# A change to a kernel

A Trainium2 kernel in raw Bass. Each change is traced through the code before it is run; then its result is given, and at the end why.

## The inputs

From the reference program:

~~~python
D_MODEL = 1024
BATCH = 1
SEQ = 256
DEPTH = 2
MIX_WIDTH = D_MODEL
GDN_HEADS = 4
GDN_HEAD_DIM = 128
GDN_WIDTH = GDN_HEADS * GDN_HEAD_DIM
GDN_CONV = 4
GDN_CHUNK = 64
NSA_HEADS = 8
NSA_KV_HEADS = 2
NSA_HEAD_DIM = 64
NSA_WIDTH = NSA_HEADS * NSA_HEAD_DIM
NSA_KV_WIDTH = NSA_KV_HEADS * NSA_HEAD_DIM
CMP_LEN = 32
CMP_STRIDE = 16
CMP_HIDDEN = 2 * NSA_HEAD_DIM
SEL_BLOCK = 64
N_SELECT = 16
WINDOW = 512
Q_BLOCK = 128
ROPE_THETA = 500000.0
ROT_DIM = NSA_HEAD_DIM // 4
D_FF = 2816
N_ADA = 9
NORM_EPS = 1e-6
IN_SIZES = (3 * GDN_WIDTH, GDN_WIDTH, GDN_HEADS, GDN_HEADS,
            NSA_WIDTH, NSA_KV_WIDTH, NSA_KV_WIDTH, NSA_KV_WIDTH,
            NSA_KV_WIDTH, NSA_KV_WIDTH, NSA_KV_WIDTH, 3 * NSA_HEADS)
IN_WIDTH = sum(IN_SIZES)
N_MIXERS = 2
N_META = 16
BLOCK = 128
EPS = 1e-6
NEG_INF = -1e30
FOX_HEADS = 16
FOX_HEAD_DIM = D_MODEL // FOX_HEADS
FOX_IN = 3 * D_MODEL + FOX_HEADS
FOX_FORGET_BIAS = 2.0
HG_HEADS = 8
HG_KEY_DIM = 128
N_GROUPS = 4
TOP_K = 2
def setup_inputs(seed=0):
    out = dict(first_inputs(seed))
    for name, value in second_inputs(seed + 1).items():
        if name != "x":
            out[name + "_2"] = value
    return out
def setup_inputs(seed=0):
    import zlib
    import numpy as np
    out = dict(_drawn_inputs(seed))
    spreads = {}
    factors = {'norm_g': 2.789,
     'gdn_norm_g': 5.031,
     'cmp_pe_k': 4.696,
     'nsa_norm_g': 4.081,
     'fox_norm_2': 3.613,
     'fox_b_f_2': 2.75,
     'fox_q_norm_2': 4.021,
     'fox_k_norm_2': 7.068,
     'hg_norm_2': 3.996,
     'hg_b_f_2': 64.0,
     'hg_lb_logits_2': 2.976,
     'hg_o_norm_2': 14.468,
     'moe_b_grp_2': 23.765,
     'moe_b_rt_2': 16.221,
     'moe_norm_2': 6.003}
    for name, (base, spread) in spreads.items():
        noise = np.random.default_rng([zlib.crc32(name.encode()), seed]).standard_normal(out[name].shape)
        drawn = base * np.exp(spread * noise) if base else spread * noise
        out[name] = jnp.asarray(drawn.astype(out[name].dtype))
    for name, factor in factors.items():
        out[name] = (out[name] * factor).astype(out[name].dtype)
    return out
~~~

## The kernel

This version passes the check below. Parts that the changes do not touch are left out, as marked.

~~~python
from contextlib import ExitStack
import numpy as np
import concourse.bass as bass
from concourse import mybir
P = 128
D = 1024
KC = D // P
T1 = 256
META = 16
T2 = T1 + META
DEPTH = 2
NADA = 9 * D // P
# ... lines 13 to 15 left out
NE = 32
W = 64
SLOTS = 2 * T2
GROUPS, PER_GROUP = 4, 8
# ... lines 20 to 24 left out
RING = 8
COLS = 256
SLAB = KC * COLS
NEG = -1e30
KT2 = ((0, META), (META, P), (META + P, P))
# ... lines 30 to 32 left out
HI_RING = 6
I32 = mybir.dt.int32
U32 = mybir.dt.uint32
ALU = mybir.AluOpType
ACT = mybir.ActivationFunctionType
X_AXIS = mybir.AxisListType.X
def layout(items):
    at, out = 0, {}
    for name, width in items:
        out[name] = (at, width)
        at += width
# ... lines 44 to 50 stand in the diff
                    ("moe_g", 2 * KC), ("a_log", DEPTH * GH), ("dt", DEPTH * GH), ("moe_b", DEPTH * 36),
                    ("fox_bf_row", FOXH), ("w2k", DEPTH * 64), ("w2v", DEPTH * 64), ("pek", DEPTH * 16),
                    ("pev", DEPTH * 16), ("wf", KC * FOXH), ("wr", DEPTH * KC * 36)])
# ... lines 54 to 60 left out
    for at, layer, first in (((0, 0), 0, ADA_PART), ((0, 1), 1, 0), ((1, 0), 1, ADA_PART)):
# ... lines 62 to 71 left out
    for st in stages:
# ... lines 73 to 139 left out
        for i, slab in ((1, 11), (2, 12)):
# ... lines 141 to 155 left out
    jobs, read, n = [], [], {"act": 0, "dve": 0}
    for st in stages:
# ... lines 158 to 166 left out
    for st in stages:
# ... lines 168 to 173 left out
        elif st[0] in ("mix", "fox", "hg"):
# ... lines 175 to 187 left out
    part = lambda w, i, at=0: rows(w[:, at + i * COLS:at + (i + 1) * COLS], KC)
# ... lines 189 to 239 left out
    return np.ascontiguousarray(np.concatenate([parts[n] for n in VEC], axis=1))
def const_pack():
# ... lines 242 to 255 left out
    out["levT"] = np.concatenate([m.T for m in lev], axis=1)
    out["cneg"] = np.concatenate([np.where(16 * np.arange(NCMP)[None] + 31 <= t0 + q, 0.0, NEG) for t0, _ in KT1], axis=1)
    d = r % 64
# ... lines 259 to 264 stand in the diff
    return np.ascontiguousarray(np.concatenate([np.asarray(out[n], np.float32) for n in CONST], axis=1))
# ... lines 266 to 283 left out
        assert key not in seen, key
# ... lines 285 to 287 left out
def build(nc, ap, stages, marks):
    plan = slab_plan(stages)
    free = releases(plan)
    with ExitStack() as ctx:
# ... lines 292 to 311 left out
        arena, arena_parts = twice("arena", [P, 21640])
        ps = ctx.enter_context(nc.psum_tensor("ps", [P, 8, 512], F32))
        col = lambda name, i=0, n=1: vec[:, VEC[name][0] + i:VEC[name][0] + i + n]
        cst = lambda name, i=0, n=P: const[:, CONST[name][0] + i:CONST[name][0] + i + n]
        ident, ones, upper = cst("ident"), cst("ones"), cst("upper")
        eps = cst("eps", 0, 1)
        def view(at, *shape, whole=arena):
            n = int(np.prod(shape))
            v = whole[:, at:at + n]
            if len(shape) == 1:
                return v
            names = "abcd"[:len(shape)]
            return v.rearrange(f"p ({' '.join(names)}) -> p {' '.join(names)}", **dict(zip(names, shape)))
        s = {n: sem(n) for n in (
            "consts", "x_in", "pos_in", "cond_ready", "table_ready", "act_chain", "dve_chain",
            "sq_ready", "ss_ready", "rstd_ready", "h_mul", "h_ready", "ada_rows", "ada_acc", "ada_chain", "ada_col", "w_hi", "w_lo",
            "h_hi", "h_lo",
            "up_done", "silu_done", "hid_done", "y_done", "y_added", "proj_done", "proj_act",
# ... lines 330 to 336 stand in the diff
            eng.wait_ge(slot_loaded[i % RING], 16 * (i // RING + 1))
# ... lines 338 to 363 left out
        def stepper(engine, l=None, path="sparse"):
            eng = {"pe": nc.tensor, "act": nc.scalar, "dve": nc.vector}[engine]
            name = (lambda e: e + "_step") if l is None else (lambda e: f"{path}_{e}{l}")
            def mark(ins, *key):
                marks.put(name(engine), key)
                ins.then_inc(s[name(engine)], 1)
            def await_(other, *key):
                eng.wait_ge(s[name(other)], marks.value(name(other), key))
            return mark, await_
        jobs, job_read = job_table(stages)
        written = x_written(stages)
        bank = lambda i, n=512: ps[:, i, 0:n]
        xs = lambda n: x[:, :, T2 - n:T2]
        QI, QO, ZS, NQK, VC, KC2, VT, SMALL = 0, 3108, 6180, 7204, 8996, 9252, 10276, 10788
        UU, PPP, LO = 0, 1024, 2048
        KCMP, HC, VCMP, CB = SMALL + 264, 11108, 11168, 11296
        VB, KBE, KD, DECT, LL, QE, TT, OT, NW, STATE, VN = (11300, 12324, 13348, 14372, 15396, 16420, 17444, 18468,
# ... lines 381 to 396 left out
        before = lambda q, e: sum(j[4] == e for j in jobs[:job_at[q]])
# ... lines 398 to 421 left out
        RT, GT, GTT, GSEL, GBC = 0, 480, 576, 848, 1392
# ... lines 423 to 428 stand in the diff
        def up_at(e, k, hh):
# ... lines 430 to 435 left out
        part = lambda at, *shape: view(at, *shape, whole=arena_parts)
# ... lines 437 to 471 left out
        def _(pe):
# ... lines 473 to 743 left out
            def hg_scan(q):
# ... lines 745 to 793 left out
                for c in range(HGH):
                    await_("act", q, "hosq", c // 4)
# ... lines 796 to 846 stand in the diff
                ysb, ge = view(YSB, 2, 512), view(GE, 2, T2)
                def up_part(e, k):
                    if k == 0:
                        await2("act", "xe", e)
                        if e >= 2:
                            await2("dve", "hte", e - 2)
# ... lines 853 to 867 left out
                def down_part(e):
                    await2("dve", "hide", e)
                    if e:
                        await2("act", "ysb", e - 1)
                    for hh in range(2):
                        slab_here(pe, slab + down_at(e, hh))
                        wt = slab_view(slab + down_at(e, hh), 2)
                        for j in range(2):
                            for dh in range(2):
                                mm = nc.tensor.matmul(ps[W * dh:W * dh + W, 3, :], hide[:, e % 2, j, W * hh:W * hh + W],
                                                      wt[:, j, 512 * dh:512 * dh + 512], start=(hh == 0 and j == 0),
# ... lines 879 to 884 stand in the diff
# ... lines 885 to 887 left out
                        for dh in range(2):
                            rows64 = slice(W * dh, W * dh + W)
# ... lines 890 to 915 stand in the diff
                def up(k):
                    ex, hh = divmod(k, 2)
# ... lines 918 to 935 left out
                def down(k):
# ... lines 937 to 941 left out
                    for d in range(KC):
# ... lines 943 to 947 left out
                        mm.then_inc(s[f"d_y{l}" if d < KC - 1 else "xd"], 1)
# ... lines 949 to 954 left out
                def step(k):
                    if k + 1 < steps:
                        if (k + 1) % 2 == 0:
# ... lines 958 to 965 stand in the diff
# ... lines 966 to 969 left out
                with pe.Fori(0, steps // 8 - 2) as it:
# ... lines 971 to 973 left out
# ... lines 974 to 982 stand in the diff
                    dense_pe(q, l, slab)
                with pe.Else():
                    sparse_pe(q, l, slab)
            summed = [0] * (len(stages) + 1)
            norms_before = [sum(r[0] != "ada" for r in stages[:q]) for q in range(len(stages) + 1)]
            def ss_pair(q, pair):
                n, nb = norm_of(stages[q])[0], norms_before[q]
                pe.wait_ge(s["sq_ready"], 4 * nb + pair + 1)
# ... lines 991 to 1058 left out
            for q, st in enumerate(stages):
# ... lines 1060 to 1130 left out
                elif st[0] == "hg":
# ... lines 1132 to 1135 left out
                    await_("dve", q, "y_hg")
# ... lines 1137 to 1144 stand in the diff
            chain = [0]
            trip = [None]
            def w(name, value, per_trip):
                act.wait_ge(s[name], value if trip[0] is None else trip[0] * per_trip + value)
# ... lines 1149 to 1152 left out
            def split_hi(i):
                m = split_at[i]
                slab_here(act, i)
                if m >= HI_RING:
                    name, value = free[split_slabs[m - HI_RING]]
# ... lines 1158 to 1256 left out
                def copy(n):
                    br, i, j = units[n]
                    _, _, vv, tiles, keys = attn_operands(st, br, i, j)
                    qn = tiles[i][1]
                    await_("pe", q, "turn", n)
                    if n >= 2:
                        await_("pe", q, "pv", n - 2)
                    for e in range(2):
                        c = 0
                        if vv[e][0][1] < P:
                            kn = vv[e][0][1]
                            ins = nc.scalar.copy(pt[0:kn, n % 2, e, 0:qn], ps[0:kn, 4 + e, 0:qn])
                            c = 1
                        if c < len(vv[e]):
                            m = len(vv[e])
                            ins = nc.scalar.copy(pt[:, n % 2, e, c * P:m * P], ps[:, 4 + e, c * P:m * P])
                    mark(ins, q, "pt", n)
# ... lines 1274 to 1332 left out
            def hg_act(q, job, st):
# ... lines 1334 to 1391 left out
                for c in range(KC):
                    await_("pe", q, "hon", c)
# ... lines 1394 to 1414 stand in the diff
                def gather(e):
                    at = act.value_load(expert_at(e), min_val=0, max_val=SLOTS)
                    if e >= 2:
                        act.wait_ge(s["xu"], 2 * NE * l + 2 * (e - 1))
                    mark2(nc.scalar.copy(view(XE, 2, KC, W)[:, e % 2], view(XS, KC, SLOTS + W)[:, :, bass.ds(at, W)]),
                          "xe", e)
                def silu_e(e):
                    act.wait_ge(s["xu"], 2 * NE * l + 2 * e + 2)
                    if e >= 2:
                        await2("dve", "hte", e - 2)
                    mark2(nc.scalar.activation(sile[:, e % 2], ps[:, e % 2, 0:STEP], ACT.Silu), "sile", e)
                def take_y(e):
                    act.wait_ge(s["xd"], 2 * NE * l + 2 * e + 2)
# ... lines 1428 to 1437 stand in the diff
                    if e + 1 < NE:
# ... lines 1439 to 1450 stand in the diff
                def gates(e):
                    w(f"gb_ps{l}", e + 1, 4)
                    nc.scalar.copy(view(GBC, 2, T2)[:, e % 2], bank(6, T2)).then_inc(s[f"gb_ready{l}"], 1)
                def step(k):
# ... lines 1455 to 1458 left out
                    for f in range(2):
# ... lines 1460 to 1466 left out
                        nc.scalar.activation(sil[:, f, 0:T2], bank(f, T2), ACT.Silu).then_inc(s[f"d_silu{l}"], 1)
                await2("pe", "gt")
# ... lines 1469 to 1476 left out
                for k in range(steps - 8, steps):
# ... lines 1478 to 1484 stand in the diff
                    dense_act(q, l)
                with act.Else():
                    sparse_act(q, l)
            def norm_root(q, n_norm, n):
                name, value = written[q]
                nc.scalar.preload_act_table_set("natural_log_exp_and_others")
                for i in range(4):
                    act.wait_ge(s[name], value if name in ("moe_x", "x_in") else value - 6 + 2 * i)
# ... lines 1493 to 1591 left out
        def _(dve):
# ... lines 1593 to 1728 left out
                        mark(nc.vector.tensor_tensor(lo[:, s4], dd[:, s4], m4, ALU.mult), q, "lo", lev, t)
# ... lines 1730 to 1837 left out
                        mark(nc.vector.tensor_tensor(rd, rd, gates, ALU.mult), q, "gden", n)
# ... lines 1839 to 1896 left out
            def hg_dve(q, job):
# ... lines 1898 to 1988 left out
                mark(nc.vector.scalar_tensor_tensor(out=ho, in0=ho, scalar=col("hg_og"), in1=sq[:], op0=ALU.mult,
# ... lines 1990 to 2042 stand in the diff
                ge, tmp, rows4 = view(GE, 2, T2), view(GTMP, 2, T2), view(ROWS, 4, T2)
                def hidden_e(e):
                    await2("act", "sile", e)
                    if e >= 2:
                        await2("pe", "turn", e - 2)
                    mark2(nc.vector.tensor_tensor(hte[:, e % 2], ps[:, e % 2, STEP:2 * STEP], sile[:, e % 2], ALU.mult),
                          "hte", e)
                def take_turn(e):
                    await2("pe", "turn", e)
# ... lines 2052 to 2054 left out
                def gate_rows(e):
# ... lines 2056 to 2058 left out
                        mark2(nc.vector.scalar_tensor_tensor(out=tmp[:, j], in0=rows4[:, j], scalar=cst("slot_id", e, 1),
                                                             in1=rows4[:, 2 + j], op0=ALU.is_equal, op1=ALU.mult),
                              "gtmp", e, j)
                    if e >= 2:
                        await2("pe", "add", e - 2, 3)
                    await2("dve", "gtmp", e, 1)
                    mark2(nc.vector.tensor_tensor(ge[:, e % 2], tmp[:, 0], tmp[:, 1], ALU.add), "ge", e)
                def add(e):
                    for i in range(4):
                        await2("pe", "add", e, i)
                        for dh in range(2):
                            d = 4 * dh + i
                            if e:
# ... lines 2072 to 2078 stand in the diff
                    gate_rows(e)
                    if e + 1 < NE:
                        hidden_e(e + 1)
# ... lines 2082 to 2149 stand in the diff
                    if e >= 2:
                        w(f"gb_ps{l}", e - 1, 4)
                    onehot = ident[0:NE, e:e + 1] if trip[0] is None else ident[0:NE, bass.ds(trip[0] * 4 + e, 1)]
# ... lines 2153 to 2166 left out
                def dense_add(k):
                    for d in range(KC):
# ... lines 2169 to 2174 left out
                        nc.vector.tensor_tensor(x[:, d], bank(4 + d % 2, T2), x[:, d], ALU.add).then_inc(s["moe_x"], 1)
                def step(k):
                    if k + 1 < steps:
                        if (k + 1) % 2 == 0 and (k + 1) // 2 + 1 < NE:
# ... lines 2179 to 2184 stand in the diff
                gated(0)
# ... lines 2186 to 2260 left out
                link(nc.vector.tensor_scalar(ang, ang, cst("invf", 0, 1), None, ALU.mult))
# ... lines 2262 to 2367 left out
~~~

## The check

Each version is built for the chip and then run in the instruction-level simulator with its race detector on. The run must end, and the outputs must be finite and agree with the reference within bounds. A version can fail by a data race, a semaphore race, a deadlock, NaN or inf, wrong values, a read of memory that it has not written, or a refusal by the build. The simulator fills memory that was never written with NaN and refuses most reads of bytes that still belong to an earlier tile.

## Change 1, to the kernel above

~~~diff
--- before.py
+++ after.py
@@ -44,7 +44,7 @@
     return out, at
 CONST, NCONST = layout([("ident", P), ("ones", P), ("upper", P), ("negrow", T2), ("strict", P), ("blk64", P),
                         ("rope", P), ("lev", LEVELS * P), ("levT", LEVELS * P), ("cneg", 2 * NCMP),
-                        ("invf", 1), ("eps", 1), ("iota", SLOTS), ("slot_id", NE), ("sel", 1)])
+                        ("invf", 1), ("eps", 1), ("iota", SLOTS), ("slot_id", NE), ("sel", 1), ("rev", PER_GROUP)])
 VEC, NVEC = layout([("c", KC), ("ada_b", DEPTH * NADA), ("norm_g", DEPTH * 3 * KC), ("final_g", KC),
                     ("conv", DEPTH * 4 * 12), ("gdn_g", DEPTH), ("nsa_g", DEPTH), ("fox_g", KC), ("qg", 1),
                     ("kg", 1), ("hg_g", KC), ("hg_bf", KC), ("hg_lb", 2 * KC), ("hg_og", 1),
@@ -259,6 +259,7 @@
     inv = np.power(np.float32(500000.0), -(d % 8).astype(np.float32) * np.float32(2.0 / ROT))
     out["invf"] = np.where(d < ROT, inv, 0.0)[:, None]
     out["eps"] = np.full((P, 1), 1e-6)
+    out["rev"] = np.broadcast_to(PER_GROUP - np.arange(PER_GROUP)[None], (P, PER_GROUP))
     out["sel"] = (r % 32 == 0)[:, None]
     out["iota"] = np.broadcast_to(np.arange(SLOTS)[None], (P, SLOTS))
     out["slot_id"] = r[:, None] % W + W * np.arange(NE)[None]
@@ -330,7 +331,7 @@
             "proj_dve", "ada_ps", "rope_ready", "out_done", "pe_step", "act_step", "dve_step",
             "xu", "xd", "moe_x",
             *(f"{n}{l}" for l in range(2) for n in ("gb_in", "gb_ps", "gb_ready", "gated", "d_up", "d_silu", "d_hid",
-                                                    "d_y", "dense_pe", "dense_act",
+                                                    "d_y", "dense_pe", "dense_act", "dense_dve",
                                                     "sparse_pe", "sparse_act", "sparse_dve")))}
         slot_loaded = [sem(f"slot{i}_loaded") for i in range(RING)]
         def slab_here(eng, i):
@@ -423,6 +424,11 @@
         MM, OH, POS, PRD, STARTS, CNT, INTS = 1936, 2032, 2224, 2320, 2512, 2544, 2580
         XE, PM, PRQ, ROWS, HTOK, XS, SILE, HTE, HIDE, YSB, GE, GTMP = (2620, 3644, 5276, 5470, 6560, 9632, 14496, 15008,
                                                                         15520, 16032, 17056, 17600)
+        HTLO = 18144
+        LG, SEL, GOH, GCAND, GEXP, EL, ECAND, EL2, TOP1, TOP2 = (RT, RT + 108, RT + 236, RT + 248, RT + 260, RT + 272,
+                                                                RT + 296, RT + 368, RT + 320, RT + 344)
+        GMAX, GIDX, EMAX1, EIDX1, EMAX2, EIDX2, GSUM, PAIR, GDEN = (RT + 204 + 3 * i for i in range(9))
+        POSQ, SLOT, SLQ, GATE = GBC, RT + 392, RT + 398, RT + 404
         most_at = view(INTS, NE + 1).bitcast(I32)[0:1, NE:NE + 1]
         def expert_at(e):
             return view(INTS, NE + 1).bitcast(I32)[0:1, e:e + 1]
@@ -796,51 +802,51 @@
                     if c >= 4:
                         await_("act", q, "hon0", c - 4)
                     mark(nc.tensor.matmul(bank(c % 4, T2), ones, sq[:, c, :], start=True, stop=True), q, "hon", c)
+            def token_rows(q, g):
+                half, t = divmod(g, 3)
+                at, size = KT2[t]
+                if g == 5:
+                    await_("dve", q, "lg")
+                for i in range(4):
+                    mm = nc.tensor.transpose(ps[0:size, g, i * P:(i + 1) * P], h[:, 4 * half + i, at:at + size], ident)
+                mark(mm, q, "htok", g)
             def sort_tokens(q, l):
                 m3 = view(MM, 3, NE)
-                for t, (at, size) in enumerate(KT2):
-                    await_("dve", q, "m", t)
-                for t, (at, size) in enumerate(KT2):
-                    for u in range(t + 1):
-                        un = KT2[u][1]
-                        tri = (upper if u == t else ones)[0:un, 0:size]
-                        mm = nc.tensor.matmul(ps[0:size, 4 + t, 0:NE], tri, m3[0:un, u], start=(u == 0), stop=(u == t))
-                    mark(mm, q, "rank", t)
+                await_("dve", q, "m")
                 for u in range(3):
                     un = KT2[u][1]
                     mm = nc.tensor.matmul(ps[:, 7, 0:NE], ones[0:un], m3[0:un, u], start=(u == 0), stop=(u == 2))
                 mark(mm, q, "count")
-                n = 0
+                for t in range(3):
+                    for u in range(t + 1):
+                        un = KT2[u][1]
+                        mm = nc.tensor.matmul(ps[:, 6, NE * t:NE * t + NE], (upper if u == t else ones)[0:un], m3[0:un, u],
+                                              start=(u == 0), stop=(u == t))
+                mark(mm, q, "rank")
+                for g in range(6):
+                    await_("act", q, "htok", g)
+            def gather(q, half, mark_at, wait_at, banks):
+                hi, lo, pm = part(HTOK, 3, D), part(HTLO, 3, D), part(PM, 3, SLOTS)
+                for t in range(3):
+                    wait_at("dve", q, "pm", half, t)
+                for k in range(KC):
+                    wait_at("dve", q, "lo", 2 + 3 * (k // 4))
+                    if k >= 4:
+                        wait_at("act", q, "xs", half, k - 4)
+                    for t, (at, size) in enumerate(KT2):
+                        for w, rows_of in enumerate((hi, lo)):
+                            mm = nc.tensor.matmul(bank(banks[k % 4], T2), rows_of[0:size, t, k * P:(k + 1) * P],
+                                                  pm[0:size, t, half * T2:(half + 1) * T2], start=(t == 0 and w == 0),
+                                                  stop=(t == 2 and w == 1))
+                    mark_at(mm, q, "xs", half, k)
+            def slot_rows(q):
+                await_("dve", q, "gates")
                 for t, (at, size) in enumerate(KT2):
-                    for b in range(2):
-                        if n >= 4:
-                            await_("act", q, "htok", n - 4)
-                        for i in range(4):
-                            mm = nc.tensor.transpose(ps[0:size, n % 4, i * P:(i + 1) * P], h[:, 4 * b + i, at:at + size],
-                                                     ident)
-                        mark(mm, q, "htok", n)
-                        n += 1
-                htok, pm = view(HTOK, 3, D), view(PM, 3, SLOTS)
-                for i in range(6):
-                    await_("act", q, "htok", i)
-                await_("dve", q, "slots", 2)
-                for t, (at, size) in enumerate(KT2):
-                    for v, c in enumerate((152, 153, 108, 109)):
-                        value = view(RT + 160 * t, 160)[0:size, c:c + 1].to_broadcast([size, P])
+                    for v, c in enumerate((SLQ, SLQ + 1, GATE, GATE + 1)):
+                        value = view(c + 2 * t, 1)[0:size].to_broadcast([size, P])
                         mm = nc.tensor.matmul(ps[:, 4 + v, at:at + size], value, ident[0:size, 0:size],
                                               start=True, stop=True)
-                mark(mm, q, "rows")
-                for t in range(3):
-                    await_("dve", q, "pm", t)
-                for k in range(KC):
-                    for b in range(2):
-                        n = 2 * k + b
-                        if n >= 4:
-                            await_("act", q, "xs", n - 4)
-                        for t, (at, size) in enumerate(KT2):
-                            mm = nc.tensor.matmul(bank(n % 4, T2), htok[0:size, t, k * P:(k + 1) * P],
-                                                  pm[0:size, t, b * T2:(b + 1) * T2], start=(t == 0), stop=(t == 2))
-                        mark(mm, q, "xs", n)
+                return mm
             def sparse_pe(q, l, slab):
                 mark2, await2 = stepper("pe", l)
                 xe, hte, hide = view(XE, 2, KC, W), view(HTE, 2, 2 * P), view(HIDE, 2, 2, P)
@@ -879,6 +885,9 @@
                                                       stop=(hh == 1 and j == 1))
                         mm.then_inc(s["xd"], 1)
                 def combine(e):
+                    if e == 0:
+                        for k in range(4, KC):
+                            await2("act", q, "xs", 1, k)
                     await2("act", "ysb", e)
                     await2("dve", "ge", e)
                     for i in range(4):
@@ -890,26 +899,37 @@
                             mm = nc.tensor.matmul(ps[:, 4 + 2 * (i % 2) + dh, 0:T2], ysb[rows64, e % 2, i * P:(i + 1) * P],
                                                   ge[rows64, e % 2], start=True, stop=True)
                         mark2(mm, "add", e, i)
-                await_("dve", q, "rows")
                 up_part(0, 0)
                 up_part(0, 1)
+                mark2(slot_rows(q), "rows")
                 for e in range(NE):
                     if e + 1 < NE:
                         up_part(e + 1, 0)
                     turn(e)
+                    if e == 0:
+                        await2("dve", "rows")
+                        gather(q, 1, mark2, lambda engine, *key: (await2 if engine == "act" else await_)(engine, *key),
+                               (4, 5, 6, 7))
                     if e + 1 < NE:
                         up_part(e + 1, 1)
                     down_part(e)
                     if e:
                         combine(e - 1)
                 combine(NE - 1)
-            def route(q, l):
+            def route(q, l, h_at):
                 wr = col("wr", l * KC * 36, KC * 36).rearrange("p (k n) -> p k n", k=KC)
-                for t, (at, size) in enumerate(KT2):
-                    for k in range(KC):
-                        mm = nc.tensor.matmul(ps[0:size, 4 + t, 0:36], h[:, k, at:at + size],
-                                              wr[:, k], start=(k == 0), stop=(k == KC - 1))
-                    mark(mm, q, "logits", t)
+                for k in range(KC):
+                    pe.wait_ge(s["h_mul"], h_at + k + 1)
+                    mm = nc.tensor.matmul(ps[0:36, 4, 0:T2], wr[:, k], h[:, k, 0:T2], start=(k == 0), stop=(k == KC - 1))
+                mark(mm, q, "lgt")
+                token_rows(q, 0)
+                await_("act", q, "lgt")
+                for t, at in enumerate((0, META, META + P)):
+                    mm = nc.tensor.transpose(ps[:, 5, 36 * t:36 * t + 36], view(GSEL, T2)[0:36, at:at + P],
+                                             ident[0:36, 0:36])
+                mark(mm, q, "lg")
+                for g in range(1, 6):
+                    token_rows(q, g)
             def dense_pe(q, l, slab):
                 steps = 2 * NE
                 mark2, await2 = stepper("pe", l, "dense")
@@ -958,8 +978,9 @@
                             spread_gates((k + 1) // 2)
                         up(k + 1)
                     down(k)
-                await_("act", q, "xs", 2 * KC - 1)
-                await_("dve", q, "rows")
+                for k in range(4, KC):
+                    await_("act", q, "xs", 0, k)
+                await2("dve", "gt")
                 for t, (at, size) in enumerate(KT2):
                     mm = nc.tensor.transpose(ps[0:NE, 7, at:at + size], view(GT, 3, NE)[0:size, t], ident[0:size, 0:size])
                 mark2(mm, "gt")
@@ -974,9 +995,10 @@
                     trip[0] = None
                 for k in range(steps - 8, steps):
                     step(k)
-            def moe_pe(q, l, slab):
-                route(q, l)
+            def moe_pe(q, l, slab, h_at):
+                route(q, l, h_at)
                 sort_tokens(q, l)
+                gather(q, 0, mark, await_, (6, 7, 0, 1))
                 await_("dve", q, "ints")
                 most = pe.value_load(most_at, min_val=0, max_val=T2)
                 with pe.If(most > W):
@@ -1137,8 +1159,7 @@
                     run_jobs(q, st, 36, 44, slab, job, behind=True)
                     slab += 20
                 elif st[0] == "moe":
-                    pe.wait_ge(s["h_mul"], n_mul)
-                    moe_pe(q, st[1], slab)
+                    moe_pe(q, st[1], slab, n_mul - KC)
                     slab += 6 * NE
         @block.scalar
         def _(act):
@@ -1394,21 +1415,13 @@
                     mark(nc.scalar.activation(sq[:, c], bank(c % 4, T2), ACT.Ln, scale=1.0 / P, bias=eps), q, "hon0", c)
                 await_("act", q, "hon0", KC - 1)
                 mark(nc.scalar.activation(sq[:], sq[:], ACT.Exp, scale=-0.5), q, "hon")
-            def sort_tokens(q, l):
-                htok, xs = view(HTOK, 3, D), view(XS, KC, SLOTS + W)
-                n = 0
-                for t, (at, size) in enumerate(KT2):
-                    for b in range(2):
-                        await_("pe", q, "htok", n)
-                        mark(nc.scalar.copy(htok[0:size, t, 4 * b * P:4 * (b + 1) * P], ps[0:size, n % 4, :]), q, "htok", n)
-                        n += 1
+            def take_sorted(q, half, mark_at, wait_at, banks):
+                xs = view(XS, KC, SLOTS + W)
                 for k in range(KC):
-                    for b in range(2):
-                        n = 2 * k + b
-                        await_("pe", q, "xs", n)
-                        if n == 0:
-                            await_("dve", q, "xpad")
-                        mark(nc.scalar.copy(xs[:, k, b * T2:(b + 1) * T2], bank(n % 4, T2)), q, "xs", n)
+                    wait_at("pe", q, "xs", half, k)
+                    if half == 1 and k == 0:
+                        await_("dve", q, "xpad")
+                    mark_at(nc.scalar.copy(xs[:, k, half * T2:(half + 1) * T2], bank(banks[k % 4], T2)), q, "xs", half, k)
             def sparse_act(q, l):
                 mark2, await2 = stepper("act", l)
                 sile, ysb = view(SILE, 2, 2 * P), view(YSB, 2, 512)
@@ -1428,10 +1441,12 @@
                     if e >= 2:
                         await2("pe", "add", e - 2, 3)
                     mark2(nc.scalar.copy(ysb[:, e % 2], ps[:, 3, :]), "ysb", e)
-                await_("act", q, "xs", 2 * KC - 1)
+                await_("act", q, "xs", 0, KC - 1)
                 gather(0)
                 gather(1)
                 silu_e(0)
+                take_sorted(q, 1, mark2, await2, (4, 5, 6, 7))
+                await2("act", q, "xs", 1, KC - 1)
                 for e in range(NE):
                     if e + 2 < NE:
                         gather(e + 2)
@@ -1439,12 +1454,18 @@
                         silu_e(e + 1)
                     take_y(e)
             def route(q, l):
-                for t in (0, 1, 2):
+                await_("pe", q, "lgt")
+                mark(nc.scalar.copy(view(GSEL, T2)[0:36], ps[0:36, 4, 0:T2]), q, "lgt")
+                hi = part(HTOK, 3, D)
+                for g in range(6):
+                    half, t = divmod(g, 3)
                     size = KT2[t][1]
-                    r = view(RT + 160 * t, 160)[0:size]
-                    await_("dve", q, "top", t)
-                    nc.scalar.activation(r[:, 64:68], r[:, 36:40], ACT.Exp, bias=r[:, 60:61], accum_out=r[:, 61:62])
-                    mark(nc.scalar.activation(r[:, 62:63], r[:, 89:90], ACT.Exp, bias=r[:, 63:64]), q, "pair", t)
+                    await_("pe", q, "htok", g)
+                    mark(nc.scalar.copy(hi[0:size, t, 4 * half * P:4 * (half + 1) * P], ps[0:size, g, :]), q, "htok", g)
+                await_("dve", q, "gx")
+                mark(nc.scalar.activation(view(GEXP, 12), view(GEXP, 12), ACT.Exp), q, "gexp")
+                await_("dve", q, "pair")
+                mark(nc.scalar.activation(view(PAIR, 3), view(PAIR, 3), ACT.Exp), q, "pair")
             def dense_act(q, l):
                 steps = 2 * NE
                 mark2, await2 = stepper("act", l, "dense")
@@ -1478,7 +1499,7 @@
                     step(k)
             def moe_act(q, l):
                 route(q, l)
-                sort_tokens(q, l)
+                take_sorted(q, 0, mark, await_, (6, 7, 0, 1))
                 await_("dve", q, "ints")
                 most = act.value_load(most_at, min_val=0, max_val=T2)
                 with act.If(most > W):
@@ -1990,53 +2011,70 @@
                                                     op1=ALU.mult), q, "hon")
                 await_("dve", q, "hon")
                 mark(nc.vector.tensor_tensor(h[:], ho, hgt, ALU.mult), q, "y_hg")
+            def low_rows(q, g):
+                half, t = divmod(g, 3)
+                size = KT2[t][1]
+                await_("act", q, "htok", g)
+                cut = slice(4 * half * P, 4 * (half + 1) * P)
+                mark(nc.vector.tensor_tensor(part(HTLO, 3, D)[0:size, t, cut], ps[0:size, g, :],
+                                             part(HTOK, 3, D)[0:size, t, cut].bitcast(F32), ALU.subtract), q, "lo", g)
+            def place(q, half):
+                io = cst("iota", half * T2, T2)
+                for t, (at, size) in enumerate(KT2):
+                    slot = view(SLOT, 3, 2)[0:size, t]
+                    pm = part(PM, 3, SLOTS)[0:size, t, half * T2:(half + 1) * T2]
+                    mark(nc.vector.tensor_scalar(pm, io[0:size], slot[:, 0:1], None, ALU.is_equal), q, "p2", half, t)
+                    await_("dve", q, "p2", half, t)
+                    mark(nc.vector.scalar_tensor_tensor(out=pm, in0=io[0:size], scalar=slot[:, 1:2],
+                                                        in1=pm.bitcast(F32),
+                                                        op0=ALU.is_equal, op1=ALU.add), q, "pm", half, t)
             def sort_tokens(q, l):
                 m3, oh = view(MM, 3, NE), view(OH, 3, 2, NE)
-                starts, cnt = view(STARTS, NE), view(CNT, NE)
-                slot_iota = cst("iota", 0, SLOTS)
+                starts, cnt, rank = view(STARTS, NE), ps[:, 7, 0:NE], ps[:, 6, 0:3 * NE].rearrange("p (t n) -> p t n", t=3)
+                pos, posq = view(POS, 3, NE), view(POSQ, 3, NE)
+                pr, prq = view(PRD, 3, 2, NE), view(PRQ, 3, 2, NE)
+                over3 = lambda v: v.rearrange("p (a n) -> p a n", a=1).to_broadcast([P, 3, NE])
+                over2 = lambda v: v.rearrange("p t (a n) -> p t a n", a=1).to_broadcast([P, 3, 2, NE])
+                for g in range(3):
+                    low_rows(q, g)
                 await_("pe", q, "count")
-                mark(nc.vector.tensor_copy(cnt, ps[:, 7, 0:NE]), q, "cnt")
-                await_("dve", q, "cnt")
                 mark(nc.vector.tensor_tensor_scan(starts, ones[:, 0:NE], cnt, 0.0, ALU.mult, ALU.add), q, "ends")
+                mark(nc.vector.tensor_reduce(view(CNT + NE, 1), cnt, X_AXIS, ALU.max), q, "most")
                 await_("dve", q, "ends")
                 mark(nc.vector.tensor_tensor(starts, starts, cnt, ALU.subtract), q, "starts")
-                mark(nc.vector.tensor_reduce(view(CNT + NE, 1), cnt, X_AXIS, ALU.max), q, "most")
-                await_("dve", q, "most")
+                await_("pe", q, "rank")
+                mark(nc.vector.tensor_tensor(pos, rank, m3, ALU.subtract), q, "pos")
                 ints = view(INTS, NE + 1).bitcast(I32)
-                nc.vector.tensor_copy(ints[:, 0:NE], starts)
-                mark(nc.vector.tensor_copy(ints[:, NE:NE + 1], view(CNT + NE, 1)), q, "ints")
-                for t, (at, size) in enumerate(KT2):
-                    r = view(RT + 160 * t, 160)[0:size]
-                    pos, pr = view(POS, 3, NE)[0:size, t], view(PRD, 3, 2, NE)[0:size, t]
-                    prq = view(PRQ, 3, 2, NE)[0:size, t]
-                    both = lambda v: v.rearrange("p (a n) -> p a n", a=1).to_broadcast([size, 2, NE])
-                    await_("pe", q, "rank", t)
-                    mark(nc.vector.tensor_tensor(pos, ps[0:size, 4 + t, 0:NE], m3[0:size, t], ALU.subtract), q, "pos", t)
-                    await_("dve", q, "pos", t)
-                    mark(nc.vector.scalar_tensor_tensor(out=prq[:, 0], in0=cst("iota", 0, NE)[0:size], scalar=float(W),
-                                                        in1=pos, op0=ALU.mult, op1=ALU.add), q, "posq", t)
-                    mark(nc.vector.tensor_tensor(pos, pos, starts[0:size], ALU.add), q, "pos2", t)
-                    await_("dve", q, "posq", t)
-                    mark(nc.vector.tensor_tensor(prq[:, 1], oh[0:size, t, 1], prq[:, 0], ALU.mult), q, "prq1", t)
-                    await_("dve", q, "prq1", t)
-                    mark(nc.vector.tensor_tensor(prq[:, 0], oh[0:size, t, 0], prq[:, 0], ALU.mult), q, "prq", t)
-                    await_("dve", q, "pos2", t)
-                    mark(nc.vector.tensor_tensor(pr, oh[0:size, t], both(pos), ALU.mult), q, "prd", t)
-                    await_("dve", q, "prd", t)
-                    mark(nc.vector.tensor_reduce(r[:, 150:152], pr, X_AXIS, ALU.add), q, "slot", t)
-                    mark(nc.vector.tensor_reduce(r[:, 152:154], prq, X_AXIS, ALU.add), q, "slots", t)
-                for t, (at, size) in enumerate(KT2):
-                    r = view(RT + 160 * t, 160)[0:size]
-                    await_("dve", q, "slots", t)
-                    pm = view(PM, 3, SLOTS)[0:size, t]
-                    io = slot_iota[0:size]
-                    mark(nc.vector.tensor_scalar(pm, io, r[:, 150:151], None, ALU.is_equal), q, "p2", t)
-                    await_("dve", q, "p2", t)
-                    mark(nc.vector.scalar_tensor_tensor(out=pm, in0=io, scalar=r[:, 151:152], in1=pm, op0=ALU.is_equal,
-                                                        op1=ALU.add), q, "pm", t)
+                await_("dve", q, "pos")
+                nc.vector.tensor_copy(ints[:, NE:NE + 1], view(CNT + NE, 1))
+                mark(nc.vector.scalar_tensor_tensor(out=posq, in0=over3(cst("iota", 0, NE)), scalar=float(W), in1=pos,
+                                                    op0=ALU.mult, op1=ALU.add), q, "posq")
+                mark(nc.vector.tensor_tensor(pos, pos, over3(starts), ALU.add), q, "pos2")
+                mark(nc.vector.tensor_copy(ints[:, 0:NE], starts), q, "ints")
+                await_("dve", q, "pos2")
+                mark(nc.vector.tensor_tensor(pr, oh, over2(pos), ALU.mult), q, "prd")
+                mark(nc.vector.tensor_tensor(prq, oh, over2(posq), ALU.mult), q, "prq")
+                await_("dve", q, "prd")
+                mark(nc.vector.tensor_reduce(view(SLOT, 3, 2), pr, X_AXIS, ALU.add), q, "slot")
+                await_("dve", q, "prq")
+                mark(nc.vector.tensor_reduce(view(SLQ, 3, 2), prq, X_AXIS, ALU.add), q, "slots")
+                await_("dve", q, "slot")
+                place(q, 0)
+                for g in range(3, 6):
+                    low_rows(q, g)
+                pair, gate = view(PAIR, 3), view(GATE, 3, 2)
+                await_("act", q, "gexp")
+                mark(nc.vector.tensor_reduce(view(GSUM, 3), view(GEXP, 3, 4), X_AXIS, ALU.add), q, "gsum")
+                await_("act", q, "pair")
+                await_("dve", q, "gsum")
+                mark(nc.vector.scalar_tensor_tensor(out=view(GDEN, 3), in0=pair, scalar=1.0, in1=view(GSUM, 3),
+                                                    op0=ALU.add, op1=ALU.mult), q, "gden")
+                await_("dve", q, "gden")
+                mark(nc.vector.reciprocal(gate[:, :, 0], view(GDEN, 3)), q, "gate1")
+                await_("dve", q, "gate1")
+                mark(nc.vector.tensor_tensor(gate[:, :, 1], gate[:, :, 0], pair, ALU.mult), q, "gates")
+                place(q, 1)
                 mark(nc.vector.memset(view(XS, KC, SLOTS + W)[:, :, SLOTS:], 0.0), q, "xpad")
-                await_("pe", q, "rows")
-                mark(nc.vector.tensor_copy(view(ROWS, 4, T2), ps[:, 4:8, 0:T2]), q, "rows")
             def sparse_dve(q, l):
                 mark2, await2 = stepper("dve", l)
                 sile, hte, hide = view(SILE, 2, 2 * P), view(HTE, 2, 2 * P), view(HIDE, 2, 2 * P)
@@ -2072,7 +2110,9 @@
                                 dve.wait_ge(s["moe_x"], MOE_ADDS * l + 2 * (8 * (e - 1) + 2 * i + dh + 1))
                             nc.vector.tensor_tensor(x[:, d], ps[:, 4 + 2 * (i % 2) + dh, 0:T2], x[:, d], ALU.add)\
                                 .then_inc(s["moe_x"], 2)
-                await_("dve", q, "rows")
+                await2("pe", "rows")
+                mark2(nc.vector.tensor_copy(view(ROWS, 4, T2), ps[:, 4:8, 0:T2]), "rows")
+                await2("dve", "rows")
                 hidden_e(0)
                 for e in range(NE):
                     take_turn(e)
@@ -2082,68 +2122,52 @@
                     if e:
                         add(e - 1)
                 add(NE - 1)
+            def first_of(q, name, values, top, cand, index, onehot, n):
+                wide = lambda v: v.rearrange("p (t a) -> p t a", a=1).to_broadcast([P, 3, n])
+                rev = cst("rev", PER_GROUP - n, n).rearrange("p (a n) -> p a n", a=1).to_broadcast([P, 3, n])
+                mark(nc.vector.tensor_reduce(top, values, X_AXIS, ALU.max), q, name + "max")
+                await_("dve", q, name + "max")
+                mark(nc.vector.tensor_tensor(cand, values, wide(top), ALU.is_equal), q, name + "eq")
+                await_("dve", q, name + "eq")
+                mark(nc.vector.tensor_tensor(cand, cand, rev, ALU.mult), q, name + "cand")
+                await_("dve", q, name + "cand")
+                mark(nc.vector.tensor_reduce(index, cand, X_AXIS, ALU.max), q, name + "idx")
+                await_("dve", q, name + "idx")
+                mark(nc.vector.tensor_tensor(onehot, rev, wide(index), ALU.is_equal), q, name + "oh")
             def route(q, l):
-                for t, (at, size) in enumerate(KT2):
-                    r = view(RT + 160 * t, 160)[0:size]
-                    await_("pe", q, "logits", t)
-                    mark(nc.vector.tensor_tensor(r[:, 0:36], ps[0:size, 4 + t, 0:36],
-                                                 col("moe_b", 36 * l, 36)[0:size], ALU.add), q, "lg", t)
-                    mark(nc.vector.memset(r[:, 40:44], NEG), q, "lpad", t)
-                    await_("dve", q, "lpad", t)
-                    mark(nc.vector.tensor_copy(r[:, 36:40], r[:, 0:4]), q, "lgrp", t)
-                    await_("dve", q, "lgrp", t)
-                    mark(nc.vector.max(r[:, 44:52], r[:, 36:44]), q, "gmax", t)
-                    await_("dve", q, "gmax", t)
-                    mark(nc.vector.max_index(r[:, 96:104].bitcast(U32), r[:, 44:52], r[:, 36:44]), q, "gidx", t)
-                    mark(nc.vector.tensor_scalar(r[:, 60:61], r[:, 44:45], -1.0, None, ALU.mult), q, "gneg", t)
-                    await_("dve", q, "gidx", t)
-                    mark(nc.vector.tensor_copy(r[:, 104:105], r[:, 96:97].bitcast(U32)), q, "gf", t)
-                    await_("dve", q, "gf", t)
-                    mark(nc.vector.tensor_scalar(r[:, 52:56], cst("iota", 0, 4)[0:size], r[:, 104:105], None,
-                                                 ALU.is_equal), q, "goh", t)
-                    await_("dve", q, "goh", t)
-                    oh = r[:, 52:56].rearrange("p (g e) -> p g e", e=1).to_broadcast([size, GROUPS, PER_GROUP])
-                    mark(nc.vector.tensor_tensor(r[:, 112:144].rearrange("p (g e) -> p g e", g=GROUPS),
-                                                 r[:, 4:36].rearrange("p (g e) -> p g e", g=GROUPS), oh, ALU.mult),
-                         q, "esel", t)
-                    await_("dve", q, "esel", t)
-                    mark(nc.vector.tensor_reduce(r[:, 80:88], r[:, 112:144].rearrange("p (g e) -> p e g", g=GROUPS),
-                                                 X_AXIS, ALU.add), q, "el", t)
-                    await_("dve", q, "el", t)
-                    mark(nc.vector.max(r[:, 88:96], r[:, 80:88]), q, "emax", t)
-                    await_("dve", q, "emax", t)
-                    mark(nc.vector.max_index(r[:, 96:104].bitcast(U32), r[:, 88:96], r[:, 80:88]), q, "eidx", t)
-                    mark(nc.vector.tensor_scalar(r[:, 63:64], r[:, 88:89], -1.0, None, ALU.mult), q, "eneg", t)
-                    await_("dve", q, "eidx", t)
-                    mark(nc.vector.tensor_copy(r[:, 106:108], r[:, 96:98].bitcast(U32)), q, "ef", t)
-                    await_("dve", q, "ef", t)
-                    mark(nc.vector.scalar_tensor_tensor(out=r[:, 106:108], in0=r[:, 104:105].to_broadcast([size, 2]),
-                                                        scalar=float(PER_GROUP), in1=r[:, 106:108], op0=ALU.mult,
-                                                        op1=ALU.add), q, "top", t)
-                for t, (at, size) in enumerate(KT2):
-                    r = view(RT + 160 * t, 160)[0:size]
-                    oh, io = view(OH, 3, 2, NE)[0:size, t], cst("iota", 0, NE)[0:size]
-                    await_("dve", q, "top", t)
-                    for j in range(2):
-                        mark(nc.vector.tensor_scalar(oh[:, j], io, r[:, 106 + j:107 + j], None, ALU.is_equal),
-                             q, "oh", t, j)
-                    await_("dve", q, "oh", t, 1)
-                    mark(nc.vector.tensor_tensor(view(MM, 3, NE)[0:size, t], oh[:, 0], oh[:, 1], ALU.add), q, "m", t)
-                for t, (at, size) in enumerate(KT2):
-                    r = view(RT + 160 * t, 160)[0:size]
-                    await_("act", q, "pair", t)
-                    mark(nc.vector.scalar_tensor_tensor(out=r[:, 108:109], in0=r[:, 62:63], scalar=1.0, in1=r[:, 61:62],
-                                                        op0=ALU.add, op1=ALU.mult), q, "wd", t)
-                    await_("dve", q, "wd", t)
-                    mark(nc.vector.reciprocal(r[:, 108:109], r[:, 108:109]), q, "w1", t)
-                    await_("dve", q, "w1", t)
-                    mark(nc.vector.tensor_tensor(r[:, 109:110], r[:, 108:109], r[:, 62:63], ALU.mult), q, "w2", t)
-                    await_("dve", q, "w2", t)
-                    g, oh = view(GT, 3, NE)[0:size, t], view(OH, 3, 2, NE)[0:size, t]
-                    mark(nc.vector.tensor_scalar(g, oh[:, 0], r[:, 108:109], None, ALU.mult), q, "g1", t)
-                    await_("dve", q, "g1", t)
-                    mark(nc.vector.scalar_tensor_tensor(out=g, in0=oh[:, 1], scalar=r[:, 109:110], in1=g, op0=ALU.mult,
-                                                        op1=ALU.add), q, "gates", t)
+                lg, goh, el = view(LG, 3, 36), view(GOH, 3, GROUPS), view(EL, 3, PER_GROUP)
+                top1, top2, el2 = view(TOP1, 3, PER_GROUP), view(TOP2, 3, PER_GROUP), view(EL2, 3, PER_GROUP)
+                bias = col("moe_b", 36 * l, 36).rearrange("p (a n) -> p a n", a=1).to_broadcast([P, 3, 36])
+                await_("pe", q, "lg")
+                mark(nc.vector.tensor_tensor(lg, ps[:, 5, 0:108].rearrange("p (t n) -> p t n", t=3), bias, ALU.add), q, "lg")
+                await_("dve", q, "lg")
+                first_of(q, "g", lg[:, :, 0:GROUPS], view(GMAX, 3), view(GCAND, 3, GROUPS), view(GIDX, 3), goh, GROUPS)
+                gmax = view(GMAX, 3).rearrange("p (t a) -> p t a", a=1).to_broadcast([P, 3, GROUPS])
+                mark(nc.vector.tensor_tensor(view(GEXP, 3, GROUPS), lg[:, :, 0:GROUPS], gmax, ALU.subtract), q, "gx")
+                await_("dve", q, "goh")
+                sel = view(SEL, 3, GROUPS, PER_GROUP)
+                each = goh.rearrange("p t (g e) -> p t g e", e=1).to_broadcast([P, 3, GROUPS, PER_GROUP])
+                mark(nc.vector.tensor_tensor(sel, lg[:, :, GROUPS:36].rearrange("p t (g e) -> p t g e", g=GROUPS), each,
+                                             ALU.mult), q, "esel")
+                await_("dve", q, "esel")
+                mark(nc.vector.tensor_reduce(el, sel.rearrange("p t g e -> p t e g"), X_AXIS, ALU.add), q, "el")
+                await_("dve", q, "el")
+                first_of(q, "e1", el, view(EMAX1, 3), view(ECAND, 3, PER_GROUP), view(EIDX1, 3), top1, PER_GROUP)
+                await_("dve", q, "e1oh")
+                mark(nc.vector.scalar_tensor_tensor(out=el2, in0=top1, scalar=NEG, in1=el, op0=ALU.mult, op1=ALU.add),
+                     q, "el2")
+                await_("dve", q, "el2")
+                first_of(q, "e2", el2, view(EMAX2, 3), view(ECAND, 3, PER_GROUP), view(EIDX2, 3), top2, PER_GROUP)
+                mark(nc.vector.tensor_tensor(view(PAIR, 3), view(EMAX2, 3), view(EMAX1, 3), ALU.subtract), q, "pair")
+                oh = view(OH, 3, 2, NE)
+                for j, top in enumerate((top1, top2)):
+                    if j:
+                        await_("dve", q, "e2oh")
+                    among = top.rearrange("p t (g e) -> p t g e", g=1).to_broadcast([P, 3, GROUPS, PER_GROUP])
+                    mark(nc.vector.tensor_tensor(oh[:, :, j].rearrange("p t (g e) -> p t g e", g=GROUPS), each, among,
+                                                 ALU.mult), q, "oh", j)
+                await_("dve", q, "oh", 1)
+                mark(nc.vector.tensor_tensor(view(MM, 3, NE), oh[:, :, 0], oh[:, :, 1], ALU.add), q, "m")
             def dense_dve(q, l):
                 steps = 2 * NE
                 def select_gates(e):
@@ -2179,6 +2203,14 @@
                             select_gates((k + 1) // 2 + 1)
                         gated(k + 1)
                     dense_add(k)
+                mark2, await2 = stepper("dve", l, "dense")
+                gate, oh = view(GATE, 3, 2), view(OH, 3, 2, NE)
+                each = gate.rearrange("p t (j e) -> p t j e", e=1).to_broadcast([P, 3, 2, NE])
+                await_("dve", q, "gates")
+                mark2(nc.vector.tensor_tensor(view(PRD, 3, 2, NE), oh, each, ALU.mult), "og")
+                await2("dve", "og")
+                mark2(nc.vector.tensor_tensor(view(GT, 3, NE), view(PRD, 3, 2, NE)[:, :, 0], view(PRD, 3, 2, NE)[:, :, 1],
+                                              ALU.add), "gt")
                 dve.wait_ge(s[f"dense_act{l}"], 1)
                 select_gates(0)
                 select_gates(1)
~~~

### Trace

1. Hunks in order.
- `CONST` gains `rev` of 8 columns, and `const_pack` fills it.
- Semaphores `dense_dve0` and `dense_dve1` are added.
- New arena offsets appear: `HTLO`, a rearranged `RT` block, and `POSQ` on `GBC`.
- PE gets `token_rows` (banks 0 to 5), count in bank 7, rank in bank 6, a two-half `gather`, and a later `slot_rows` (banks 4 to 7). `combine(0)` gains waits.
- PE `route` writes transposed logits to bank 4 and turns them into bank 5, with a per-chunk `h_mul` wait. `dense_pe` waits change.
- ACT gets `take_sorted` by halves, and the `lgt`, `htok`, `gexp` and `pair` steps.
- DVE gets `low_rows`, `place`, a batched `sort_tokens`, `first_of`, a batched `route`, and `og`/`gt` in the dense path.

2. Space and overlap.
- From `RT`: LG 0–108, SEL 108–204, nine triples 204–231, GOH 236, GCAND 248, GEXP 260–272, EL 272–296, ECAND 296–320, TOP1 320, TOP2 344–368, EL2 368–392, SLOT 392, SLQ 398, GATE 404–410. All lie below GT at 480.
- POSQ takes 1392–1488, below 1936.
- HTLO takes 18144 + 3·1024 = 21216, inside 21640, and GTMP ends at 17600 + 544 = 18144. Nothing here collides.

3. Are the full-partition reads of `lg` written everywhere? `lgt` writes `ps[0:36, 4, 0:T2]`, and ACT copies 36 rows × 272 columns to GSEL. The transposes take `at:at + P` for 0, 16 and 144, ending at 272, so each output has 128 partitions. Tile 0 rows 16 to 127 hold duplicate tokens: finite, and dropped later by `[0:un]` and `[0:size]`. No NaN can enter.

4. `pe.wait_ge(s["h_mul"], h_at + k + 1)` with `h_at = n_mul - KC` runs from `n_mul - 7` to `n_mul`. The last value is the old wait, so `token_rows` sees all of `h`. That chunk k is the (k+1)th increment, and which banks the norm reads while multiplying, lie in left-out lines. The printed lines show no conflict.

5. Banks in `route`. Bank 4 is read by ACT under `lgt`, and PE awaits ACT `lgt` before group 4. Bank 5 holds the logits, and `if g == 5: await_("dve", q, "lg")` guards the overwrite. `low_rows` reads bank g only after `await_("act", q, "htok", g)`, so ACT and DVE do not read one bank at once. The Trainium skill's PSUM page names even read against read as a collision; this wait removes it.

6. `first_of` for n = 4 takes `rev` columns 4 to 7, values 4, 3, 2, 1; n = 8 takes 8 down to 1. The largest candidate is the first maximum, and `rev == index` marks exactly that column. `el2` adds −1e30 to the first choice. ECAND is rewritten for `e2` only after `e1oh`, hence after `e1idx`. `pair` reads EMAX2 after the wait on `e2max`. GEXP and PAIR are exponentiated in place after `gx` and `pair`, and DVE waits for both. The gate is 1/((1+pair)·sum), as before.

7. The sort.
- Rank places three groups in bank 6 at columns 0, 32 and 64, one after another. The PSUM page says `first_mm` clears bits, not data, so finished groups keep their sums.
- `ones[0:un]` and `upper[0:un]` give 128 output partitions, so `rank` is fully written.
- `cnt` is now a PSUM operand of scan, reduce and subtract, with only one PSUM input in each.
- The wait on `pos` stands fourth after `ends`, `most` and `starts` on one counter, so `pos2` sees `starts` and the copy of `most` sees its value. The `most` copy into `ints` is unmarked, but `ints` is a later increment of the same in-order engine.
- Is the in-place `pos2` safe behind `posq`? It is write after read on one engine with identical element order and no wait between the two; likely safe, but nothing printed orders it.

8. `gather(q, 0, …, (6, 7, 0, 1))`.
- `pm 0` comes after the DVE reads of banks 6 and 7. ACT `htok` 0 to 5 were awaited, and `lo 2` covers banks 0 and 1.
- k = 4 waits `lo 5` and ACT `xs 0 0`. k = 7 waits `xs 0 3`.
- DVE reaches `lo 3..5` after `place(q, 0)`, needing only ACT `htok`, which needs only PE and DVE `lg`. No cycle.
- `hi`, `lo` and `pm` come from the same aliased view `arena_parts`, and the `.bitcast(F32)` reads suggest a reduced matmul type; its definition is left out. The difference is kept in `lo`, so the two matmuls restore most of the precision through a 0/1 matrix.

9. Sparse start. ACT runs `gather(0)` and `gather(1)` before half 1 of XS exists. Do they read it? This path needs `most <= W`, so starts are 0 and at most 64, and columns end by 128 < 272. With actual addresses neither half 1 nor the pad is touched. Later gathers follow `await2("act", q, "xs", 1, KC - 1)`, and `xpad` was awaited at half 1, k = 0.

10. Order through the sparse path.
- PE: `up_part(0)` waits `xe 0`, which follows all of `xs 0`, so banks 0, 1, 6 and 7 are free; banks 4 and 5 were freed by `lo 5`. Then `slot_rows`, `up_part(1, 0)` on `xe 1` already issued, `turn(0)`, DVE `rows`, `gather` 1.
- DVE: `rows`, `hidden_e(0)` on `sile 0`, which ACT issues before `take_sorted`. `hidden_e(1)` waits `sile 1`, behind half 1, which does not depend on it. The chain ends.
- `combine(0)` waits `xs 1` for k = 4 to 7, the last readers of banks 4 to 7.

11. Keys. Half 1 marks go through `mark2` on `sparse_pe`/`sparse_act`. The lambda sends ACT waits to `await2` and DVE `pm`/`lo` waits to `await_`, where they were put. `slot_rows` uses `SLQ + 2t`, which matches `view(SLQ, 3, 2)`. Key names stay distinct per engine.

12. Dense path. PE waits `xs 0` 4 to 7 and DVE `gt` before writing bank 7. `gt` follows `place(q, 1)` and `xpad` in DVE order, and ACT's first wait there is PE `gt`. So late DVE writes to PM and XS are finished before the dense buffers are used. `og` reads GATE after `gates`, and that wait also covers PRD's earlier reader, an earlier instruction of the same engine. The counters are the newly declared `dense_dve{l}`.

13. Weighing. No fault was followed to a failure. The riskiest new access is the early `gather(1)` on half-written XS, closed by `most <= W` together with ACT's own wait on `xs 0` 7. The remaining doubts are the unseen norm lines behind the per-chunk `h_mul` wait, and a race check that might take the dynamic slice as the whole buffer. The forecast is a pass; a data race is the likeliest alternative.

Verdict before the run: it passes the check (chance of passing: 77 in 100).

### Result

The version passed the check.

## Why change 1 passed

A near version read memory that it had not written, or went out of bounds:

~~~text
RuntimeError: Attempt to read data for sbuf tensor arena (id: 21) accessed memory that's potentially conflicting with
  - arena_parts (line 293, 
~~~

From that version to this one:

~~~diff
--- before.py
+++ after.py
@@ -2018,5 +2018,5 @@
                 cut = slice(4 * half * P, 4 * (half + 1) * P)
                 mark(nc.vector.tensor_tensor(part(HTLO, 3, D)[0:size, t, cut], ps[0:size, g, :],
-                                             view(HTOK, 3, D)[0:size, t, cut], ALU.subtract), q, "lo", g)
+                                             part(HTOK, 3, D)[0:size, t, cut].bitcast(F32), ALU.subtract), q, "lo", g)
             def place(q, half):
                 io = cst("iota", half * T2, T2)
@@ -2027,5 +2027,5 @@
                     await_("dve", q, "p2", half, t)
                     mark(nc.vector.scalar_tensor_tensor(out=pm, in0=io[0:size], scalar=slot[:, 1:2],
-                                                        in1=view(PM, 3, SLOTS)[0:size, t, half * T2:(half + 1) * T2],
+                                                        in1=pm.bitcast(F32),
                                                         op0=ALU.is_equal, op1=ALU.add), q, "pm", half, t)
             def sort_tokens(q, l):
@@ -2046,6 +2046,6 @@
                 mark(nc.vector.tensor_tensor(pos, rank, m3, ALU.subtract), q, "pos")
                 ints = view(INTS, NE + 1).bitcast(I32)
+                await_("dve", q, "pos")
                 nc.vector.tensor_copy(ints[:, NE:NE + 1], view(CNT + NE, 1))
-                await_("dve", q, "pos")
                 mark(nc.vector.scalar_tensor_tensor(out=posq, in0=over3(cst("iota", 0, NE)), scalar=float(W), in1=pos,
                                                     op0=ALU.mult, op1=ALU.add), q, "posq")
~~~

The passing version could most easily have broken where DVE reads back bytes held under the second arena handle. `arena, arena_parts = twice("arena", [P, 21640])` makes two handles, and `part` is `view` on `arena_parts`. ACT writes `hi` through `part(HTOK, 3, D)`, and DVE writes `pm` through `part(PM, 3, SLOTS)`. What keeps it right is that the reads use the same handle: `part(HTOK, 3, D)[0:size, t, cut].bitcast(F32)` in `low_rows`, and `in1=pm.bitcast(F32)` in `place`. Every printed read of these bytes under `part`, the gather matmuls included, has its writer under `part` too.

The near version read both through `view`, that is `arena`, and the simulator refused: "read data for sbuf tensor arena" potentially conflicting with `arena_parts`. The message is cut off and names no instruction. The first refused read is likely the one in `low_rows`, since it runs before `place(q, 0)`; not run separately. The diff has a third difference that the message does not report: the near version copied `view(CNT + NE, 1)` into `ints` before the wait on `pos`, so no printed wait that covers the `most` reduce, which writes its source, stood between that reduce and the copy. This is likely a second fault, on the read after write within one engine that the Vector engine page warns of; it was not run alone. Step 7 of the trace checked this wait in the passing version.

The rule that decides the near version comes from its message: the simulator refuses most reads under one tensor handle of bytes last written under the other. That the handles share bytes on a chip is likely, since `twice` is not printed; the near version's effect there is not run.

The trace in hindsight. The forecast was right. Step 8 came nearest to the real danger: it saw that `hi`, `lo` and `pm` share "the same aliased view `arena_parts`" and noted the `.bitcast(F32)` reads, but took them as a precision matter and never asked whether a read through `view` would be refused. Step 13 called the early `gather(1)` the riskiest access instead.

Steps 4 and 8 rested partly on left-out lines, and so did step 10, for `turn` and the banks of `up_part`. Step 13's worry about dynamic slices was a guess. The pass settles, for the simulator, the first of step 13's two doubts, the per-chunk `h_mul` wait; it settles the dynamic slice only if the run took the sparse path, `most <= W`.

To carry over. When a change reads back SBUF bytes of an arena that has two handles, check that each read uses the handle of the last write, with a bitcast for the dtype, and not the other handle at the same offset.
